# A change to a kernel

A Trainium2 kernel in raw Bass for eight cores. Each change is traced through the code before it is run; then its result is given, and at the end why.

## The inputs

From the reference program:

~~~python
D_MODEL = 2048
BATCH = 8
SEQ = 2048
DEPTH = 1
GRID_W = 64
Q_BLOCK = 128
A_HEADS = 8
A_HEAD_DIM = 64
A_V_DIM = 2 * A_HEAD_DIM
A_WIDTH = A_HEADS * A_V_DIM
B_HEADS = 8
B_KV_HEADS = 2
B_GROUP = B_HEADS // B_KV_HEADS
B_HEAD_DIM = 128
B_WIDTH = B_HEADS * B_HEAD_DIM
ROPE_SECTION = B_HEAD_DIM // 2
ROPE_THETA = 10000.0
N_BRANCHES = 2
IN_SIZES = (
    A_HEADS * 2 * A_HEAD_DIM,
    A_HEADS * 2 * A_HEAD_DIM,
    A_WIDTH,
    A_WIDTH,
    B_HEADS * B_HEAD_DIM,
    B_KV_HEADS * B_HEAD_DIM,
    B_KV_HEADS * B_HEAD_DIM,
    B_WIDTH,
    N_BRANCHES * D_MODEL,
)
IN_COLS = sum(IN_SIZES)
NORM_EPS = 1e-6
def setup_inputs(seed: int = 0) -> dict:
    key = jax.random.key(seed)
    ks = jax.random.split(key, 16)
    f32 = jnp.float32
    def gain(k, n):
        return (jnp.ones((DEPTH, n), f32) + 0.01 * jax.random.normal(k, (DEPTH, n), f32))
    return {
        "x": jax.random.normal(ks[0], (BATCH, SEQ, D_MODEL), f32),
        "norm_g": gain(ks[1], D_MODEL),
        "w_in": jax.random.normal(ks[2], (DEPTH, D_MODEL, IN_COLS), f32) * D_MODEL ** -0.5,
        "a_lambda_q1": 0.1 * jax.random.normal(ks[3], (DEPTH, A_HEAD_DIM), f32),
        "a_lambda_k1": 0.1 * jax.random.normal(ks[4], (DEPTH, A_HEAD_DIM), f32),
        "a_lambda_q2": 0.1 * jax.random.normal(ks[5], (DEPTH, A_HEAD_DIM), f32),
        "a_lambda_k2": 0.1 * jax.random.normal(ks[6], (DEPTH, A_HEAD_DIM), f32),
        "a_subln_g": gain(ks[7], A_V_DIM),
        "b_qnorm_g": gain(ks[8], B_HEAD_DIM),
        "b_knorm_g": gain(ks[9], B_HEAD_DIM),
        "w_proj_a": jax.random.normal(ks[10], (DEPTH, A_WIDTH, D_MODEL), f32) * A_WIDTH ** -0.5,
        "w_proj_b": jax.random.normal(ks[11], (DEPTH, B_WIDTH, D_MODEL), f32) * B_WIDTH ** -0.5,
        "w_out": jax.random.normal(ks[12], (DEPTH, D_MODEL, D_MODEL), f32) * D_MODEL ** -0.5,
        "final_g": jnp.ones((D_MODEL,), f32) + 0.01 * jax.random.normal(ks[13], (D_MODEL,), f32),
    }
~~~

## The kernel

This version passes the check below. Parts that the changes do not touch are left out, as marked.

~~~python
import math
from contextlib import ExitStack
import numpy as np
import concourse.bass as bass
import concourse.mybir as mybir
from concourse.bass_utils import run_bass_kernel_spmd
F32 = mybir.dt.float32
BF16 = mybir.dt.bfloat16
U8 = mybir.dt.uint8
AF = mybir.ActivationFunctionType
ALU = mybir.AluOpType
AX = mybir.AxisListType
S = 2048
D = 2048
KC = 16
NB = 16
BS = 512
# ... lines 18 to 20 left out
GRID_W = 64
NROW = BS // GRID_W
LAM_INIT = 0.8 - 0.6 * math.exp(0.0)
# ... lines 24 to 35 stand in the diff
    def __init__(self, sems, known):
        self.sems = sems
        self.total = {}
        self.value = {}
        self.known = known
    def up(self, name, key, by=1):
        self.total[name] = self.total.get(name, 0) + by
        self.value[(name, key)] = self.total[name]
        return self.sems[name], by
    def of(self, name, key):
        return self.sems[name], (self.known[(name, key)] if self.known else 1)
class Eng:
    def __init__(self, eng):
        self.eng = eng
        self.seen = {}
    def wait_ge(self, sem, value):
        if self.seen.get(id(sem), 0) < value:
            self.seen[id(sem)] = value
            self.eng.wait_ge(sem, value)
def fill_order():
    out = []
    for h in range(8):
        k, q = ("k", "q") if h < 7 else ("kB", "qB")
# ... lines 59 to 67 stand in the diff
        row = [("qB", h, 2), ("pv", J - 2), ("gB", h, 0), ("pv", J - 1), ("qB", h, 3), ("pv", J), ("gB", h, 1),
               ("pv", J + 1), ("qB", h + 1, 0), ("pv", J + 2), ("gB", h, 2), ("pv", J + 3), ("qB", h + 1, 1),
               ("pv", J + 4), ("gB", h, 3), ("pv", J + 5)]
        if h == 0:
            row[3], row[4] = row[4], row[3]
        if h in (1, 2):
            row.insert(3, ("kB", 1, 2 * h - 2))
            row.insert(8, ("kB", 1, 2 * h - 1))
        out.append([x for x in row if x[0] != "qB" or x[1] < 8])
    return [[x for x in row if x] for row in out]
T_EXP, T_MM = 1.22, 0.2157
T_ACT = {"g": 1.86, "gB": 1.86, "kB": 0.6, "qB": 0.6, "n": 0.8, "r": 1.25}
# ... lines 80 to 85 stand in the diff
    order = fill_order()
    for hh, head in enumerate(order):
        branch, h = ("A", hh) if hh < 8 else ("B", hh - 8)
        units = 64 if branch == "A" else 32
# ... lines 90 to 96 stand in the diff
        for u in range(units):
            i = len(rows)
# ... lines 99 to 105 stand in the diff
                                       hh < 7 and (u == units - 1 or pe + T_MM / 2 < total_pe * act / total_act)):
                x, k = steps[at]
                pe += width(x) * T_MM
# ... lines 109 to 111 left out
                else:
                    mine.append((x, k, k + 1))
# ... lines 114 to 119 left out
            assert at == len(steps) or u < units - 1
            parts.append(mine)
    return rows, parts, done, aux
ROWS, PARTS, DONE, AUX = rows_of_program()
NR = len(ROWS)
DONE_ROW = {x: i for i, names in enumerate(DONE) for x in names}
def tile_of(i):
    br, h, u = ROWS[i]
    if br == "A":
        return h * 16 + u // 4, u // 2 % 2, u % 2
    return 128 + h * 16 + u // 2, 0, u % 2
def last_row(T):
    return T * 4 + 3 if T < 128 else 512 + (T - 128) * 2 + 1
def stage0_order():
    out = []
    for nb in range(NB):
        out += [("v0", nb), ("vb", nb)]
        if nb >= 4:
            out.append(("v1", nb - 4))
        if nb in (7, 9, 11, 15):
            out.append(("k", 0, (7, 9, 11, 15).index(nb)))
        if nb in (8, 10, 12):
            out.append(("q", 0, (8, 10, 12).index(nb)))
    return out + [("v1", nb) for nb in range(12, 16)]
def place_banks():
    bank, before = {}, {}
    last = {4: None, 5: None, 6: None}
    free = {4: 0.0, 5: 0.0, 6: 0.0}
# ... lines 148 to 166 stand in the diff
    kp, n = {0: None, 1: None}, 0
    for i in range(NR):
        for x in DONE[i]:
            if x[0] == "pv" and x[1] < 64:
                SQ_BEFORE[("n", x[1])], sq = sq, ("n", x[1])
            elif x[0] in ("kB", "qB"):
                SQ_BEFORE[("r", x)], sq = sq, ("r", x)
                s, n = (n % 2, n + 1) if i >= 544 else (0, 0)
                KP_SLOT[x], KP_BEFORE[x], kp[s] = s, kp[s], x
                assert KP_BEFORE[x] is None or i - DONE_ROW[KP_BEFORE[x]] >= AUX_LAG + 2
            elif x[0] in ("g", "gB"):
                E_BEFORE[x], e = e, x
        for a in AUX[i]:
            if a[0] == "n" or a[1][0] == "kB":
# ... lines 181 to 188 left out
    for half in range(2):
# ... lines 190 to 192 left out
WORDER = weight_order()
WSLOT = {k: i % NW for i, k in enumerate(WORDER)}
N_RING = len([k for k in WORDER if k[0] not in ("ga", "gb", "yz")])
def program(nc, known):
    def din(name, shape):
        return nc.dram_tensor(name, list(shape), F32, kind="ExternalInput").ap()
# ... lines 199 to 208 left out
    cid_d = din("cident", [128, 512])
# ... lines 210 to 216 left out
    up, of = C.up, C.of
    def sb(name, cols, dt=BF16):
        return nc.alloc_sbuf_tensor(name, [128, cols], dt).ap()
    U = [sb("u0", KC * 1024), sb("u1", KC * 1024)]
    U3 = [u.rearrange("p (k s) -> p k s", k=KC) for u in U]
    VR = sb("vr", 9 * 2048)
# ... lines 223 to 233 left out
    CID = sb("cid", 512)
    PCOL = sb("pcol_s", 3, F32)
    ROPE = sb("rope", 256, F32)
    SMALL = sb("small", 64, F32)
    SSQ = sb("ssq", 64, F32)
    ident, ones, swapm, dcorr = (CID[:, i * 128:(i + 1) * 128] for i in range(4))
# ... lines 240 to 244 left out
    SUMS, RCP = SMALL[:, 8:10], SMALL[:, 10:12]
    def asum(T, m, half):
        c = 16 + 4 * (T % 4) + 2 * m + half
        return SMALL[:, c:c + 1]
    def rq(h, t, n=1):
        c = 32 + 16 * (h % 2) + t
        return SMALL[:, c:c + n]
    KX = [[KXR[:, (2 * b + m) * 2048:(2 * b + m + 1) * 2048] for m in range(2)] for b in range(2)]
    QX = [QXR[:, m * 2048:(m + 1) * 2048] for m in range(2)]
    P1 = [P1S[:, i * 2048:(i + 1) * 2048] for i in range(3)]
    P2 = [P2R[:, i * 2048:(i + 1) * 2048] for i in range(2)]
    SG = [P1S[:, 6144 + i * BS:6144 + (i + 1) * BS] for i in range(4)]
    WT = [WTR[:, i * 4096:(i + 1) * 4096].rearrange("p (k q) -> p k q", k=NB) for i in range(3)]
    EM = TMP[:, 0:2048].bitcast(F32)
    RA = TMP[:, 2048:4096].bitcast(F32)
    SQ = TMP[:, 4096:5120].bitcast(BF16)
    RS = TMP[:, 5120:7168].bitcast(F32)
# ... lines 262 to 264 left out
    kT = [KX[0][0], VR[:, 8 * 2048:9 * 2048]]
    WKB1 = P2[0].rearrange("p (k c) -> p k c", k=KC)
    oag = [VR[:, h * 2048:(h + 1) * 2048] for h in range(8)]
    obg = [KX[0][1], KX[1][0], KX[1][1], QX[1], KX[0][0], VB[:, 0:2048], P2[0], P2[1]]
# ... lines 269 to 274 stand in the diff
    WV = [[w.rearrange("p (k c) -> p k c", k=8) for w in ws] for ws in WV]
    WVB = TMP[:, 0:8192].bitcast(BF16).rearrange("p (k c) -> p k c", k=KC)
    mT0 = [WTR[:, c * 1024:(c + 1) * 1024] for c in range(12)] + [P1S[:, c * 1024:(c + 1) * 1024] for c in range(4)]
    sa = [TMP[:, i * 4096:i * 4096 + 2048].bitcast(F32) for i in range(2)]
    sbt = [TMP[:, i * 4096 + 2048:i * 4096 + 4096].bitcast(F32) for i in range(2)]
    WO = [[P1[2], P1S[:, 6144:8192], QX[0], VB[:, 2048:4096]],
          [VR[:, i * 2048:(i + 1) * 2048] for i in range(4)],
# ... lines 282 to 287 left out
    JK = VR[:, 8 * 2048:8 * 2048 + BS]
    PSA = nc.alloc_psum_tensor("psA", [128, 2048], F32).ap()
    PSB = nc.alloc_psum_tensor("psB", [128, 2048], F32).ap()
# ... lines 291 to 296 stand in the diff
        t0 = ts * 128 % 1024
        return (mT0[kc] if ts < 8 else U3[0][:, kc, :])[:, t0:t0 + 128]
    OUT = [(ts, ob) for ob in range(4) for ts in range(LEAD)] + [(ts, ob) for ts in range(LEAD, NB) for ob in range(4)]
    def tensor_program(eng):
        pe = Eng(eng)
        def wait_bank(x):
            b = BEFORE[x]
            if b is None:
                return
            if b[0] in ("v0", "vb"):
                pe.wait_ge(*of("ve", b))
            elif b[0] == "v1":
                pe.wait_ge(*of("vd", b))
            elif b[0] in ("k", "q"):
                pe.wait_ge(*of("kv", b))
            elif b[0] in ("g", "gB"):
                pe.wait_ge(*of("sg", b))
            elif b[0] in ("kB", "qB"):
# ... lines 315 to 320 stand in the diff
                pe.wait_ge(*of("sw", b[1]))
        def project(x, lo, hi):
            key = (x[0], x[1])
            if lo == 0:
                wait_bank(x)
                if key == ("kB", 1):
                    pe.wait_ge(*of("dwx", 0))
                else:
                    pe.wait_ge(*of("dw%d" % WSLOT[key], key))
            w = WKB1 if key == ("kB", 1) else W4[:, WSLOT[key]]
            for kc in range(lo, hi):
                r = eng.matmul(PS[BANK[x]][:, :], lhsT=w[:, kc, :], rhs=u_tokens(kc, x[2] * BS, BS),
# ... lines 333 to 350 stand in the diff
                v = VR4[:, J // 8 + 1, kb, :] if J < 64 else VB4[:, (J - 64) // 32, kb, :]
# ... lines 352 to 358 stand in the diff
            elif x[0] == "vb":
                pe.wait_ge(*of("dvb", 0))
                values(x, lambda kc: WVB[:, kc, :], 256)
            elif x[0] == "v1":
# ... lines 363 to 370 stand in the diff
        pe.wait_ge(*of("dcid", 0))
        def scores_a(i):
            T, m, half = tile_of(i)
            h, t = T // 16, T % 16
            if i >= 2:
                pe.wait_ge(*of("ex", i - 2))
            if h:
                pe.wait_ge(*of("dk1", (1, 32)))
            pe.wait_ge(*of("kv", ("k", h, 3)))
            pe.wait_ge(*of("kv", ("q", h, t // 4)))
# ... lines 381 to 396 left out
        def scores_b(i):
            T, m, half = tile_of(i)
            h, t = (T - 128) // 16, T % 16
            gk = h // 4
            pe.wait_ge(*of("ex", i - 2))
            pe.wait_ge(*of("ro", ("kB", gk, 3)))
            pe.wait_ge(*of("ro", ("qB", h, t // 4)))
# ... lines 404 to 407 left out
        def sums(kind, x):
            wait_bank((kind, x))
            if kind == "n":
                pe.wait_ge(*of("qd", x))
                eng.matmul(PS[BANK[("n", x)]][:, 0:256], lhsT=ones, rhs=SQ[:, 0:256], start=True, stop=True).then_inc(*up("nr", ("n", x)))
            else:
                pe.wait_ge(*of("sq", x))
                if x[0] == "qB":
                    for j in range(4):
                        eng.matmul(PS[BANK[("r", x)]][:, j:j + 1], lhsT=SQ[:, j * 128:(j + 1) * 128], rhs=ones[:, 0:1],
                                   start=True, stop=True)
                else:
                    eng.matmul(PS[BANK[("r", x)]][:, :], lhsT=ones, rhs=SQ, start=True, stop=True)
# ... lines 421 to 426 stand in the diff
            else:
                scores_b(i)
            for x, lo, hi in PARTS[i]:
                if x[0] == "pv":
                    weights_by_values(x[1], lo, hi)
                else:
# ... lines 433 to 438 stand in the diff
            key = (x, half, c)
            if n >= 2:
                pe.wait_ge(*of("gt", (n - 2, x)))
            pe.wait_ge(*of("dw%d" % WSLOT[key], key))
            for kc in range(KC):
                r = eng.matmul(PS[j][:, :], lhsT=W4[:, WSLOT[key], kc, :], rhs=u_tokens(kc, half * 1024 + tb * BS, BS),
                               start=(kc == 0), stop=(kc == KC - 1))
            r.then_inc(*up("pj", (x, n)))
        def branch(n, x):
            half, c, tb = n // 32, n // 2 % 16, n % 2
            j = (0 if n % 2 else 4) + (2 if x == "y" else 3)
            key = ("yz", half, c)
            src, k0 = (oag, 0) if x == "y" else (obg, 8)
            t0 = half * 1024 + tb * BS
            if n >= 2:
                pe.wait_ge(*of("mm", (n - 2, x)))
            if x == "y":
                pe.wait_ge(*of("ep", 63))
            else:
                pe.wait_ge(*of("oc", 127))
            pe.wait_ge(*of("dw%d" % WSLOT[key], key))
            for kc in range(8):
                r = eng.matmul(PS[j][:, :], lhsT=W4[:, WSLOT[key], k0 + kc, :], rhs=src[kc][:, t0:t0 + BS],
                               start=(kc == 0), stop=(kc == 7))
            r.then_inc(*up("pj", (x, n)))
        for j in (4, 5, 6):
            b = BANK_LAST[j]
            if b[0] in ("g", "gB"):
                pe.wait_ge(*of("sg", b))
            elif b[0] in ("n", "r"):
# ... lines 469 to 480 stand in the diff
        for n in range(64):
            if n >= 2:
# ... lines 483 to 486 left out
        for g, (ts, ob) in enumerate(OUT):
            if g < 8:
                pe.wait_ge(*of("mg", 62 + g // 4))
                pe.wait_ge(*of("gt", (62 + g // 4, "gb")))
            else:
                pe.wait_ge(*of("ad", g - 8))
            pe.wait_ge(*of("dwo%d" % ob, 3 if ob == 0 else 0))
            if ts >= 8:
                pe.wait_ge(*of("mg", 63))
# ... lines 496 to 499 left out
    def scalar_program(eng):
        act = Eng(eng)
        act.wait_ge(*of("sm", "prod"))
        eng.activation(out=ev, in_=prod, func=AF.Exp).then_inc(*up("nm", "ev"))
        def norm_x(nb):
            ss, ln, rr = (SSQ[:, k * NB + nb:k * NB + nb + 1] for k in range(3))
# ... lines 506 to 519 stand in the diff
            eng.activation(out=VR4[:, 1:5, nb, :], in_=PS[BANK[("v0", nb)]].rearrange("p (s d) -> p s d", s=4),
                           func=AF.Copy).then_inc(*up("ve", ("v0", nb)))
            act.wait_ge(*of("pj", ("vb", nb)))
            eng.activation(out=VB4[:, :, nb, :], in_=PS[BANK[("vb", nb)]][:, 0:256].rearrange("p (s d) -> p s d", s=2),
                           func=AF.Copy).then_inc(*up("ve", ("vb", nb)))
        def exp_row(i):
            T, m, half = tile_of(i)
            act.wait_ge(*of("sc", i))
            if T >= 128:
                dst, scale = P1[T % 3], rq((T - 128) // 16, T % 16)
                act.wait_ge(*of("rs", ("r", ("qB", (T - 128) // 16, T % 16 // 4))))
# ... lines 531 to 540 stand in the diff
                           accum_out=asum(T, m, half)).then_inc(*up("ex", i))
        def silu_exp(x):
            act.wait_ge(*of("pj", x))
            if E_BEFORE[x] is not None:
                act.wait_ge(*of("sg", E_BEFORE[x]))
            eng.activation(out=EM, in_=PS[BANK[x]][:, :], func=AF.Exp, scale=-1.0).then_inc(*up("em", (x, 0)))
# ... lines 547 to 549 left out
            eng.activation(out=EM, in_=EM, func=AF.Exp, scale=-1.0).then_inc(*up("em", x))
        def square(x):
            act.wait_ge(*of("pj", x))
            act.wait_ge(*of("kp", x))
            if SQ_BEFORE[("r", x)] is not None:
                act.wait_ge(*of("nr", SQ_BEFORE[("r", x)]))
            eng.activation(out=SQ, in_=PS[BANK[x]][:, :], func=AF.Square).then_inc(*up("sq", x))
        def rsqrt_queries(x):
            r4 = rq(x[1], 4 * x[2], 4)
            act.wait_ge(*of("nr", ("r", x)))
            eng.activation(out=r4, in_=PS[BANK[("r", x)]][:, 0:4], func=AF.Ln, bias=128 * EPS).then_inc(*up("ln", ("r", x)))
            act.wait_ge(*of("ln", ("r", x)))
            eng.activation(out=r4, in_=r4, func=AF.Exp, scale=-0.5).then_inc(*up("rs", ("r", x)))
        def rsqrt_of(a):
# ... lines 564 to 566 left out
            if b is not None and b[0] == "n":
                act.wait_ge(*of("ep", b[1]))
# ... lines 569 to 599 left out
        for g, (ts, ob) in enumerate(OUT):
# ... lines 601 to 607 left out
            eng.activation(out=JK, in_=t[:, ob * BS:(ob + 1) * BS], func=AF.Square, accum_out=ss4[:, ob:ob + 1]).then_inc(*up("fn", g))
            if ob == 3:
                ss, ln, rr = (SSQ[:, 32 + 3 * (ts % 8) + k:33 + 3 * (ts % 8) + k] for k in range(3))
                if ts >= 8:
                    act.wait_ge(*of("rd", ts - 8))
                act.wait_ge(*of("fn", g))
                eng.activation(out=JK[:, 0:4], in_=ss4, func=AF.Copy, accum_out=ss).then_inc(*up("fn", ("ss", ts)))
                act.wait_ge(*of("fn", ("ss", ts)))
                eng.activation(out=ln, in_=ss, func=AF.Ln, scale=1.0 / D, bias=EPS).then_inc(*up("fn", ("ln", ts)))
                act.wait_ge(*of("fn", ("ln", ts)))
                eng.activation(out=rr, in_=ln, func=AF.Exp, scale=-0.5).then_inc(*up("fn", ("rr", ts)))
    def vector_program(eng):
# ... lines 620 to 622 left out
        eng.tensor_tensor(out=LPROD, in0=LAMV[:, 0:128], in1=LAMV[:, 128:256], op=ALU.mult).then_inc(*up("sm", "lprod"))
        dve.wait_ge(*of("sm", "lprod"))
        eng.reduce_sum(out=prod, in_=LPROD.rearrange("p (a b) -> p a b", a=2), axis=AX.X).then_inc(*up("sm", "prod"))
        dve.wait_ge(*of("nm", "ev"))
        eng.tensor_tensor(out=lam, in0=SMALL[:, 2:3], in1=SMALL[:, 3:4], op=ALU.subtract).then_inc(*up("sm", "lam"))
        dve.wait_ge(*of("sm", "lam"))
        eng.tensor_scalar(out=neglam, in0=lam, scalar1=LAM_INIT, scalar2=-1.0, op0=ALU.add, op1=ALU.mult).then_inc(*up("sm", "neglam"))
        eng.tensor_scalar(out=sub08, in0=sub_col, scalar1=1.0 - LAM_INIT, scalar2=None, op0=ALU.mult).then_inc(*up("sm", "sub08"))
        def scale_x(nb):
            dve.wait_ge(*of("dng", 0))
# ... lines 633 to 639 stand in the diff
            dve.wait_ge(*of("pj", ("v1", nb)))
            eng.tensor_copy(out=VR4[:, 5:9, nb, :],
                            in_=PS[BANK[("v1", nb)]].rearrange("p (s d) -> p s d", s=4)).then_inc(*up("vd", ("v1", nb)))
        def keys_out(x):
            _, h, tb = x
# ... lines 645 to 649 left out
            r.then_inc(*up("kv", x))
        def queries_out(x):
            _, h, tb = x
            dve.wait_ge(*of("pj", x))
            if h:
                dve.wait_ge(*of("sc", last_row((h - 1) * 16 + 4 * tb + 3)))
            for m in range(2):
# ... lines 657 to 665 stand in the diff
                values_out(nb - 4)
            if nb in (7, 9, 11, 15):
                keys_out(("k", 0, (7, 9, 11, 15).index(nb)))
            if nb in (8, 10, 12):
                queries_out(("q", 0, (8, 10, 12).index(nb)))
        for nb in range(12, 16):
            values_out(nb)
        dve.wait_ge(*of("sm", "sub08"))
        def normalise_a(T):
# ... lines 675 to 677 left out
            dve.wait_ge(*of("ex", i))
            eng.tensor_tensor(out=SUMS, in0=s4[:, :, 0], in1=s4[:, :, 1], op=ALU.add).then_inc(*up("ns", (T, 0)))
            dve.wait_ge(*of("ns", (T, 0)))
            eng.reciprocal(out=RCP, in_=SUMS).then_inc(*up("ns", (T, 1)))
            dve.wait_ge(*of("ns", (T, 1)))
            eng.tensor_scalar(out=P2[T % 2], in0=P2[T % 2], scalar1=RCP[:, 1:2], scalar2=neglam, op0=ALU.mult,
                              op1=ALU.mult).then_inc(*up("ns", (T, 2)))
            eng.tensor_scalar(out=P1[T % 3], in0=P1[T % 3], scalar1=RCP[:, 0:1], scalar2=None, op0=ALU.mult).then_inc(*up("ns", (T, 3)))
            dve.wait_ge(*of("ns", (T, 3)))
            eng.tensor_tensor(out=P1[T % 3], in0=P1[T % 3], in1=P2[T % 2], op=ALU.add).then_inc(*up("wn", T))
        def normalise_b(T):
            i = last_row(T)
            a0 = 16 + 4 * (T % 4)
            dve.wait_ge(*of("ex", i))
            eng.tensor_tensor(out=SUMS[:, 0:1], in0=SMALL[:, a0:a0 + 1], in1=SMALL[:, a0 + 1:a0 + 2], op=ALU.add).then_inc(*up("ns", (T, 0)))
            dve.wait_ge(*of("ns", (T, 0)))
            eng.reciprocal(out=RCP[:, 0:1], in_=SUMS[:, 0:1]).then_inc(*up("ns", (T, 1)))
            dve.wait_ge(*of("ns", (T, 1)))
            eng.tensor_scalar(out=P1[T % 3], in0=P1[T % 3], scalar1=RCP[:, 0:1], scalar2=None, op0=ALU.mult).then_inc(*up("wn", T))
        def output_a(J):
            b = SQ_BEFORE[("n", J)]
            dve.wait_ge(*of("pv", J))
            if J:
                dve.wait_ge(*of("ep", J - 1))
            eng.tensor_copy(out=OT, in_=PS[7][:, 0:256]).then_inc(*up("oc", J))
            dve.wait_ge(*of("oc", J))
            if b is not None:
                dve.wait_ge(*of("nr", b))
            eng.tensor_tensor(out=SQ[:, 0:256], in0=OT, in1=OT, op=ALU.mult).then_inc(*up("qd", J))
        def output_a2(J):
            h, j = J // 8, J % 8
            dve.wait_ge(*of("rs", ("n", J)))
            dve.wait_ge(*of("sg", ("g", h, j // 2)))
            dve.wait_ge(*of("oc", J))
            eng.tensor_tensor(out=OT, in0=OT, in1=RS[:, 0:256], op=ALU.mult).then_inc(*up("rp", ("A", J)))
            dve.wait_ge(*of("rp", ("A", J)))
            eng.scalar_tensor_tensor(out=oag[h][:, j * 256:(j + 1) * 256], in0=OT, scalar=sub08,
                                     in1=SG[j // 2][:, j % 2 * 256:j % 2 * 256 + 256], op0=ALU.mult,
                                     op1=ALU.mult).then_inc(*up("ep", J))
        def output_b(J):
            h, j = (J - 64) // 8, J % 8
            dve.wait_ge(*of("pv", J))
# ... lines 720 to 725 stand in the diff
        def gain_times(x):
            dve.wait_ge(*of("pj", x))
            if KP_BEFORE[x] is not None:
                dve.wait_ge(*of("nr", ("r", KP_BEFORE[x])))
            eng.tensor_scalar(out=KP[KP_SLOT[x]], in0=PS[BANK[x]][:, :], scalar1=gains[x[0]], scalar2=None, op0=ALU.mult).then_inc(*up("kp", x))
        def rope(x):
            kind, h, tb = x
            dst = kT[h] if kind == "kB" else qT
# ... lines 734 to 737 left out
            dve.wait_ge(*of("kp", x))
            for half in range(2):
# ... lines 740 to 746 left out
                eng.tensor_tensor(out=ps[p_, :].rearrange("p (a b) -> p a b", b=64),
                                  in0=ps[p_, :].rearrange("p (a b) -> p a b", b=64), in1=st,
                                  op=ALU.mult).then_inc(*up("rp", (x, 1 + 2 * half)))
                eng.tensor_tensor(out=RA[p_, :].rearrange("p (a b) -> p a b", b=64),
                                  in0=KP[KP_SLOT[x]][p_, :].rearrange("p (a b) -> p a b", b=64), in1=ct,
                                  op=ALU.mult).then_inc(*up("rp", (x, 2 + 2 * half)))
            dve.wait_ge(*of("rp", (x, 4)))
            if kind == "qB":
                dve.wait_ge(*of("sc", last_row((112 if h == 0 else 128 + (h - 1) * 16) + 4 * tb + 3)))
                eng.tensor_tensor(out=dst[:, tb * BS:(tb + 1) * BS], in0=RA, in1=ps, op=ALU.add).then_inc(*up("ro", x))
                return
            eng.tensor_tensor(out=RA, in0=RA, in1=ps, op=ALU.add).then_inc(*up("sw", x))
            dve.wait_ge(*of("sw", x))
# ... lines 760 to 762 left out
            eng.tensor_tensor(out=dst[:, tb * BS:(tb + 1) * BS], in0=RA, in1=RS, op=ALU.mult).then_inc(*up("ro", x))
        def first_after(i):
            for x in DONE[i]:
                if x[0] == "k":
                    keys_out(x)
                elif x[0] == "q":
                    queries_out(x)
                elif x[0] in ("kB", "qB"):
                    gain_times(x)
                elif x[0] == "pv" and x[1] < 64:
                    output_a(x[1])
                elif x[0] == "pv":
                    output_b(x[1])
        def then_after(i):
            for x in DONE[i]:
                if x[0] in ("g", "gB"):
                    silu_end(x)
            for kind, x in AUX[i]:
                if kind == "n":
                    output_a2(x)
# ... lines 783 to 788 stand in the diff
                first_after(i - 1)
            T = tile_of(i)[0]
            if i == last_row(T):
                if T < 128:
# ... lines 793 to 802 stand in the diff
            j = 0 if n % 2 else 4
            dve.wait_ge(*of("gt", (n, "ga")))
            dve.wait_ge(*of("pj", ("y", n)))
            eng.tensor_tensor(out=sa[n % 2], in0=PS[j + 2][:, :], in1=sa[n % 2], op=ALU.mult).then_inc(*up("mm", (n, "y")))
            dve.wait_ge(*of("gt", (n, "gb")))
            dve.wait_ge(*of("pj", ("z", n)))
            eng.tensor_tensor(out=sbt[n % 2], in0=PS[j + 3][:, :], in1=sbt[n % 2], op=ALU.mult).then_inc(*up("mm", (n, "z")))
            dve.wait_ge(*of("mm", (n, "z")))
            dst = (mT0[c] if half == 0 else U3[0][:, c, :])[:, tb * BS:(tb + 1) * BS]
            eng.tensor_tensor(out=dst, in0=sa[n % 2], in1=sbt[n % 2], op=ALU.add).then_inc(*up("mg", n))
        def finish_tile(ts):
# ... lines 814 to 817 left out
            for half in range(2):
                c_ = slice(half * 1024, half * 1024 + 1024)
                r = eng.scalar_tensor_tensor(out=t[:, c_], in0=t[:, c_], scalar=rr, in1=FG[:, c_], op0=ALU.mult, op1=ALU.mult)
                r.then_inc(*up("rd", (ts, 0) if half == 0 else ts))
        for g, (ts, ob) in enumerate(OUT):
# ... lines 823 to 825 left out
            eng.tensor_tensor(out=t[:, ob * BS:(ob + 1) * BS], in0=PS[(g + 4) % 8][:, :], in1=t[:, ob * BS:(ob + 1) * BS],
                              op=ALU.add).then_inc(*up("ad", g))
# ... lines 828 to 830 left out
    def gpsimd_program(eng):
        pool = Eng(eng)
        def ring(i):
            key = WORDER[i]
            slot = i % NW
            if i in (2, 3):
                pool.wait_ge(*of("pj", ("v0", NB - 1)))
# ... lines 838 to 845 left out
            elif key[0] in ("ga", "gb"):
                src = win_d[CHUNK[key[0]] + key[2]]
            else:
                src = win_d[CHUNK[key[0]] + key[1]]
            eng.dma_start(out=WR[:, slot * 2048:(slot + 1) * 2048], in_=src).then_inc(*up("dw%d" % slot, key, 16))
        def values_weights(hf, q):
            src = wv_d[hf][:, q * 2048:(q + 1) * 2048].rearrange("p (k c) -> p k c", k=4)
            eng.dma_start(out=WV[hf][q // 2][:, q % 2 * 4:q % 2 * 4 + 4, :], in_=src).then_inc(*up("dv%d" % hf, q, 16))
# ... lines 854 to 859 stand in the diff
        for q in range(4):
            pool.wait_ge(*of("xb", q))
            values_weights(1, q)
        pool.wait_ge(*of("xb", 4))
# ... lines 864 to 870 stand in the diff
        pool.wait_ge(*of("mz", ("k", 1)))
        for m in range(2):
# ... lines 873 to 876 left out
        pool.wait_ge(*of("pj", ("v1", NB - 1)))
        for m in range(2):
            eng.memset(KX[1][m][64:128, :], 0.0).then_inc(*up("mz", ("k1", m)))
        pool.wait_ge(*of("mz", ("k1", 1)))
        for m in range(2):
            positions(KX[1][m], kaug_d, "dk1", m)
        for i in range(4, len(WORDER)):
            ring(i)
            if WORDER[i] == ("gB", 0):
                pool.wait_ge(*of("wn", 127))
                eng.dma_start(out=P2[0], in_=win_d[CHUNK["kB"] + 1]).then_inc(*up("dwx", 0, 16))
# ... lines 888 to 892 left out
        eng.dma_start(out=VR[:, 0:8192], in_=wout_d[1]).then_inc(*up("dwo1", 0, 16))
        eng.dma_start(out=VR[:, 8192:16384], in_=wout_d[2]).then_inc(*up("dwo2", 0, 16))
        eng.dma_start(out=KXR, in_=wout_d[3]).then_inc(*up("dwo3", 0, 16))
    def sync_program(eng):
        sp = Eng(eng)
        eng.dma_start(out=PCOL[:, :], in_=pcol_d[:, :]).then_inc(*up("dc0", 0, 16))
        eng.dma_start(out=LAMV, in_=lamv_d[:, :]).then_inc(*up("dc1", 0, 16))
        eng.dma_start(out=xs[0], in_=x_d[0:128, :]).then_inc(*up("dx0", 0, 16))
        eng.dma_start(out=NG, in_=ng_d[:, :]).then_inc(*up("dng", 0, 16))
# ... lines 902 to 920 stand in the diff
        for ts in range(4):
            x_tile(ts)
        sp.wait_ge(*of("pj", ("z", 63)))
        for ts in range(4, NX):
            x_tile(ts)
        sp.wait_ge(*of("mg", 63))
        eng.dma_start(out=FG, in_=fg_d[:, :]).then_inc(*up("dfg", 0, 16))
        for ts in range(NB):
            rows_ = slice(ts * 128, (ts + 1) * 128)
            if ts == NB - 1:
                sp.wait_ge(*of("rd", (ts, 0)))
                eng.dma_start(out=out_d[rows_, 0:1024], in_=xh[ts % NX][:, 0:1024]).then_inc(*up("do%d" % (ts % NX), (ts, 0), 16))
                sp.wait_ge(*of("rd", ts))
                eng.dma_start(out=out_d[rows_, 1024:2048], in_=xh[ts % NX][:, 1024:2048]).then_inc(*up("dlast", 0, 16))
                continue
            sp.wait_ge(*of("rd", ts))
            eng.dma_start(out=out_d[rows_, :], in_=xh[ts % NX]).then_inc(*up("do%d" % (ts % NX), ts, 16))
            if ts + NX < NB:
                sp.wait_ge(*of("do%d" % (ts % NX), ts))
                x_tile(ts + NX)
        for ts in range(NB - NX, NB - 1):
            sp.wait_ge(*of("do%d" % (ts % NX), ts))
        sp.wait_ge(*of("do%d" % ((NB - 1) % NX), (NB - 1, 0)))
        sp.wait_ge(*of("dlast", 0))
# ... lines 945 to 958 left out
def make_consts(S):
    ident = np.eye(128, dtype=np.float32)
# ... lines 961 to 973 left out
    rows = np.arange(32, dtype=np.float32)
# ... lines 975 to 1024 left out
def kernel(x, norm_g, w_in, a_lambda_q1, a_lambda_k1, a_lambda_q2, a_lambda_k2, a_subln_g, b_qnorm_g,
           b_knorm_g, w_proj_a, w_proj_b, w_out, final_g):
    x = np.asarray(x)
    B, S, _ = x.shape
# ... lines 1029 to 1036 left out
~~~

## The check

Each version is built for the chip and then run in the instruction-level simulator with its race detector on. The run must end, and the outputs must be finite and agree with the reference within bounds. A version can fail by a data race, a semaphore race, a deadlock, NaN or inf, wrong values, a read of memory that it has not written, or a refusal by the build. The simulator fills memory that was never written with NaN and refuses most reads of bytes that still belong to an earlier tile.

## Change 1, to the kernel above

~~~diff
--- before.py
+++ after.py
@@ -24,12 +24,13 @@
 NW = 4
 NX = 7
 LEAD = 7
+T_TR = 0.63
 CHUNK = {"q": 0, "k": 8, "g": 16, "qB": 24, "kB": 32, "gB": 34, "ga": 42, "gb": 58}
 SEMS = ("pj", "sc", "pv", "nr", "ot",
         "nm", "ve", "ex", "em", "sq", "ln", "rs", "gt", "fn",
-        "sm", "xb", "vd", "kv", "ns", "wn", "sg", "oc", "qd", "ep", "kp", "rp", "sw", "ro", "mm", "mg", "ad", "rd", "mz",
+        "sm", "xb", "vd", "kv", "ns", "wn", "sg", "oc", "qd", "ep", "kp", "rp", "sw", "ro", "mm", "mg", "ad", "rd", "mz", "xt", "ud", "ua",
         "dc0", "dc1", "dng", "drope", "dcid", "dv0", "dv1", "dvb", "daug", "dk1", "dwx", "dfg", "dlast",
-        "dt0", "dt1", "dt2") \
+        "tr", "tv") \
     + tuple(f"dw{i}" for i in range(NW)) + tuple(f"dx{i}" for i in range(NX)) + tuple(f"do{i}" for i in range(NX)) \
     + tuple(f"dwo{i}" for i in range(4))
 class Counts:
@@ -59,9 +60,11 @@
         n = h + 1 if h < 7 else 0
         prev = [("pv", 8 * (h - 1) + j) if h else None for j in (6, 7)]
         pv = [("pv", 8 * h + j) for j in range(6)]
-        row = [("q", h, 3), prev[0], (k, n, 0), prev[1], ("g", h, 0), (k, n, 1), pv[0], (k, n, 2), pv[1],
-                    ("g", h, 1), pv[2], (k, n, 3), pv[3], (q, n, 0), ("g", h, 2), pv[4], (q, n, 1), pv[5],
-                    (q, n, 2), ("g", h, 3)]
+        late = [(q, n, 0), pv[3]] if h < 7 else [pv[3], (q, n, 0)]
+        last = [(q, n, 2), pv[5]] if h < 7 else [pv[5], (q, n, 2)]
+        row = [("q", h, 3), prev[0], (k, n, 0), ("g", h, 0), prev[1], (k, n, 1), pv[0], (k, n, 2), pv[1],
+                    ("g", h, 1), pv[2], (k, n, 3), *late, ("g", h, 2), pv[4], (q, n, 1),
+                    *last, ("g", h, 3)]
         out.append([x for x in row if x != ("qB", 0, 2)])
     for h in range(8):
         J = 64 + 8 * h
@@ -80,6 +83,12 @@
 AUX_LAG = 3
 def width(x):
     return 0.5 if x[0] == "pv" else 1.0
+def turn_row(T, c):
+    return 4 * T + 7 + c if T < 128 else 512 + 2 * (T - 128) + 4 + c
+TURN = [[] for _ in range(768 + 12)]
+for T_ in range(256):
+    for c_ in range(2):
+        TURN[turn_row(T_, c_)].append((T_, c_))
 def rows_of_program():
     rows, parts = [], []
     done, aux = [[] for _ in range(768 + 12)], [[] for _ in range(768 + 12)]
@@ -90,7 +99,7 @@
         steps = [(x, k) for x in head for k in range(16)]
         total_act = units * T_EXP + sum(T_ACT.get(x[0], T_ACT["n"] if x[0] == "pv" and x[1] < 64 else 0.0)
                                         + (T_ACT["r"] if x[0] in ("kB", "qB") else 0.0) for x in head)
-        total_pe = units * 2 * T_MM + sum(width(x) * T_MM for x, k in steps)
+        total_pe = units * 2 * T_MM + T_TR * sum(len(TURN[len(rows) + u]) for u in range(units)) + sum(width(x) * T_MM for x, k in steps)
         quarters = [(n, k) for n, x in enumerate(head) for k in ((8, 16) if x[0] == "pv" else (4, 8, 12, 16))]
         act = pe = 0.0
         at = 0
@@ -99,7 +108,7 @@
             rows.append((branch, h, u))
             act += T_EXP + sum(T_ACT.get(x[0], 0.0) for x in (done[i - 1] if i else []))
             act += sum(T_ACT[a[0]] for a in (aux[i - 1] if i else []))
-            pe += 2 * T_MM
+            pe += 2 * T_MM + T_TR * len(TURN[i])
             mine = []
             goal = (u + 1) * len(quarters) // units
             while at < len(steps) and (at < 16 * quarters[goal - 1][0] + quarters[goal - 1][1] if goal and hh >= 7 else
@@ -148,19 +157,33 @@
     for n, x in enumerate(stage0_order()):
         b = 4 + n % 3
         bank[x], before[x], last[b] = b, last[b], x
-    def take(x, until):
-        b = min(free, key=lambda j: (free[j], j))
+    def take(x, until, row):
+        closed = [j for j in free if not (last[j] in DONE_ROW and DONE_ROW[last[j]] > row)]
+        b = min(closed, key=lambda j: (free[j], j))
         bank[x], before[x], last[b], free[b] = b, last[b], x, until
+    waiting = []
     for i in range(NR):
         for x, lo, hi in PARTS[i]:
             if x[0] != "pv" and lo == 0:
-                take(x, DONE_ROW[x] + (3.0 if x[0][0] == "g" else 2.0))
+                take(x, DONE_ROW[x] + (3.0 if x[0][0] == "g" else 2.0), i)
         for kind, x in AUX[i]:
-            take((kind, x), i + (1.3 if kind == "r" and x[0] == "qB" else 1.7))
+            take((kind, x), i + (1.3 if kind == "r" and x[0] == "qB" else 1.7), i)
             if kind == "r":
-                take(("w", x), i + 3.2)
+                take(("w", x), i + 3.2, i)
+        waiting += TURN[i]
+        TURN[i] = []
+        while waiting and min([free[j] for j in free if not (last[j] in DONE_ROW and DONE_ROW[last[j]] > i)] + [9e9]) <= i:
+            T, c = waiting.pop(0)
+            TURN[i].append((T, c))
+            take(("t", T, c), i + 1.2, i)
+    assert not waiting
     return bank, before, last
 BANK, BEFORE, BANK_LAST = place_banks()
+TURN_AT = {t: i for i, ts in enumerate(TURN) for t in ts}
+for i_ in range(NR):
+    for x_, lo_, hi_ in PARTS[i_]:
+        if x_[0] == "pv" and lo_ == 0:
+            assert TURN_AT[2 * x_[1] + 1, 1] < i_
 SQ_BEFORE, RS_BEFORE, E_BEFORE, KP_BEFORE, KP_SLOT = {}, {}, {}, {}, {}
 def chain_uses():
     sq = rs = e = None
@@ -269,6 +292,7 @@
     xs = [WTR[:, i * 4096:(i + 1) * 4096].bitcast(F32) for i in range(2)]
     xb = P1[0:2]
     NG = P2R.bitcast(F32)
+    JX = VR[:, 0:2048]
     LAMV = ROPE
     LPROD = TMP[:, 8192:8704].bitcast(F32)
     WV = [[WR[:, 4096:8192], P1S[:, 4096:8192]], [KXR[:, 4096:8192], WTR[:, 8192:12288]]]
@@ -291,6 +315,8 @@
     PS = [(PSA if j < 4 else PSB)[:, (j % 4) * 512:(j % 4 + 1) * 512] for j in range(8)]
     def pair(i):
         return PSA[:, (i % 2) * 1024:(i % 2 + 1) * 1024]
+    def turn_bank(T, c):
+        return PS[2 * (T - 254) + c if T >= 254 else BANK[("t", T, c)]][:, :].bitcast(BF16)
     def u_tokens(kc, t0, n):
         return U3[t0 // 1024][:, kc, t0 % 1024:t0 % 1024 + n]
     def m_of(ts, kc):
@@ -315,6 +341,8 @@
                 pe.wait_ge(*of("sq", b))
             elif b[0] in ("n", "r"):
                 pe.wait_ge(*of("ln", b))
+            elif b[0] == "t":
+                pe.wait_ge(*of("tv", b))
             elif b[1][0] == "qB":
                 pe.wait_ge(*of("ro", b[1]))
             else:
@@ -333,18 +361,32 @@
                                start=(kc == 0), stop=(kc == KC - 1))
             if hi == KC:
                 r.then_inc(*up("pj", x))
+        def wait_tile(nb):
+            pe.wait_ge(*of("ud", nb))
+            pe.wait_ge(*of("ua", nb))
+        def transposes(nb):
+            pe.wait_ge(*of("dcid", 0))
+            pe.wait_ge(*of("xb", nb))
+            if nb >= 2:
+                pe.wait_ge(*of("ud", nb - 2))
+                pe.wait_ge(*of("ua", nb - 2))
+            for kc in range(KC):
+                bank = PS[2 * (nb % 2) + kc // 8][:, :].bitcast(BF16)
+                r = eng.transpose(bank[:, kc % 8 * 128:(kc % 8 + 1) * 128], xb[nb % 2][:, kc * 128:(kc + 1) * 128], ident)
+                if kc % 8 == 7:
+                    r.then_inc(*up("xt", (nb, kc // 8)))
         def values(x, w, n):
             wait_bank(x)
             nb = x[1]
-            pe.wait_ge(*of("dt%d" % (nb % 2), ("x", nb)))
+            wait_tile(nb)
             for kc in range(KC):
                 r = eng.matmul(PS[BANK[x]][:, 0:n], lhsT=u_tokens(kc, nb * 128, 128), rhs=w(kc),
                                start=(kc == 0), stop=(kc == KC - 1))
             r.then_inc(*up("pj", x))
         def weights_by_values(J, lo, hi):
             if lo == 0:
-                pe.wait_ge(*of("dt%d" % (2 * J % 3), 2 * J))
-                pe.wait_ge(*of("dt%d" % ((2 * J + 1) % 3), 2 * J + 1))
+                pe.wait_ge(*of("tv", ("t", 2 * J, 1)))
+                pe.wait_ge(*of("tv", ("t", 2 * J + 1, 1)))
                 if J:
                     pe.wait_ge(*of("oc", J - 1))
             for kb in range(lo, hi):
@@ -352,7 +394,10 @@
                 r = eng.matmul(PS[7][:, 0:256], lhsT=v, rhs=WT[J % 3][:, kb, :], start=(kb == 0), stop=(kb == NB - 1))
             if hi == NB:
                 r.then_inc(*up("pv", J))
+        transposes(0)
         for x in stage0_order():
+            if x[0] == "v0" and x[1] + 1 < NB:
+                transposes(x[1] + 1)
             if x[0] == "v0":
                 pe.wait_ge(*of("dv0", 3))
                 values(x, lambda kc: WV[0][kc // 8][:, kc % 8, :], 512)
@@ -363,8 +408,8 @@
                 pe.wait_ge(*of("dv1", 3))
                 values(x, lambda kc: WV[1][kc // 8][:, kc % 8, :], 512)
             else:
-                pe.wait_ge(*of("dt0", ("x", 4 * x[2] + 2)))
-                pe.wait_ge(*of("dt1", ("x", 4 * x[2] + 3)))
+                wait_tile(4 * x[2] + 2)
+                wait_tile(4 * x[2] + 3)
                 project(x, 0, KC)
         pe.wait_ge(*of("nm", (NB - 1, 0)))
         pe.wait_ge(*of("daug", (("k", 1), 32)))
@@ -421,6 +466,15 @@
                 wait_bank(("w", x))
                 pe.wait_ge(*of("kp", x))
                 eng.matmul(PS[BANK[("w", x)]][:, :], lhsT=swapm, rhs=KP[KP_SLOT[x]], start=True, stop=True).then_inc(*up("nr", ("r", x)))
+        def turn(T, c):
+            x = ("t", T, c)
+            if T < 254:
+                wait_bank(x)
+            pe.wait_ge(*of("wn", T))
+            for k in range(8):
+                kb = 8 * c + k
+                r = eng.transpose(turn_bank(T, c)[:, k * 128:(k + 1) * 128], P1[T % 3][:, kb * 128:(kb + 1) * 128], ident)
+            r.then_inc(*up("tr", x))
         for i in range(NR):
             if i < 512:
                 scores_a(i)
@@ -433,6 +487,8 @@
                     project(x, lo, hi)
             for kind, x in AUX[i]:
                 sums(kind, x)
+            for T, c in TURN[i]:
+                turn(T, c)
         def gate(n, x):
             half, c, tb = n // 32, n // 2 % 16, n % 2
             j = (0 if n % 2 else 4) + (x == "gb")
@@ -469,12 +525,20 @@
                 pe.wait_ge(*of("ln", b))
             elif b[0] == "w":
                 pe.wait_ge(*of("ro", b[1]))
+            elif b[0] == "t":
+                pe.wait_ge(*of("tv", b))
             else:
                 pe.wait_ge(*of("sq", b))
         gate(0, "ga")
         weights_by_values(126, 0, NB)
+        pe.wait_ge(*of("ex", NR - 2))
+        turn(254, 0)
+        turn(254, 1)
         gate(0, "gb")
         pe.wait_ge(*of("ex", NR - 1))
+        turn(255, 0)
+        turn(255, 1)
+        pe.wait_ge(*of("tv", ("t", 254, 1)))
         gate(1, "ga")
         weights_by_values(127, 0, NB)
         gate(1, "gb")
@@ -506,14 +570,21 @@
             act.wait_ge(*of("dx%d" % (nb % 2), nb))
             if nb:
                 act.wait_ge(*of("nm", (nb - 1, 0)))
-            eng.activation(out=PSA, in_=xs[nb % 2], func=AF.Square, accum_out=ss).then_inc(*up("nm", (nb, 0)))
+            eng.activation(out=JX, in_=xs[nb % 2], func=AF.Square, accum_out=ss).then_inc(*up("nm", (nb, 0)))
             act.wait_ge(*of("nm", (nb, 0)))
             eng.activation(out=ln, in_=ss, func=AF.Ln, scale=1.0 / D, bias=EPS).then_inc(*up("nm", (nb, 1)))
             act.wait_ge(*of("nm", (nb, 1)))
             eng.activation(out=rr, in_=ln, func=AF.Exp, scale=-0.5).then_inc(*up("nm", (nb, 2)))
+        def half_out(nb):
+            act.wait_ge(*of("xt", (nb, 1)))
+            eng.activation(out=U3[nb // 8][:, 8:16, nb % 8 * 128:(nb % 8 + 1) * 128], in_=PS[2 * (nb % 2) + 1][:, :].bitcast(BF16).rearrange(
+                "p (k s) -> p k s", k=8), func=AF.Copy).then_inc(*up("ua", nb))
         norm_x(0)
+        half_out(0)
         norm_x(1)
         for nb in range(NB):
+            if nb + 1 < NB:
+                half_out(nb + 1)
             if nb + 2 < NB:
                 norm_x(nb + 2)
             act.wait_ge(*of("pj", ("v0", nb)))
@@ -531,10 +602,9 @@
             else:
                 dst, scale = (P2[T % 2] if m else P1[T % 3]), float(2.0 ** (-(T // 16 + 1)))
             if m == 0 and half == 0 and T >= 3:
-                act.wait_ge(*of("dt%d" % (T % 3), T - 3))
+                act.wait_ge(*of("tr", ("t", T - 3, 1)))
             if m == 0 and half == 0 and T < 3:
-                act.wait_ge(*of("dt0", ("x", 14)))
-                act.wait_ge(*of("dt1", ("x", 15)))
+                act.wait_ge(*of("xt", (NB - 1, 1)))
             if m == 1 and half == 0 and T >= 2:
                 act.wait_ge(*of("wn", T - 2))
             eng.activation(out=dst[:, half * 1024:(half + 1) * 1024], in_=pair(i), func=AF.Exp, scale=scale,
@@ -633,7 +703,7 @@
             dve.wait_ge(*of("dx%d" % (nb % 2), nb))
             dve.wait_ge(*of("nm", (nb, 2)))
             if nb >= 2:
-                dve.wait_ge(*of("dt%d" % (nb % 2), ("x", nb - 2)))
+                dve.wait_ge(*of("xt", (nb - 2, 1)))
             eng.scalar_tensor_tensor(out=xb[nb % 2], in0=xs[nb % 2], scalar=SSQ[:, 2 * NB + nb:2 * NB + nb + 1], in1=NG,
                                      op0=ALU.mult, op1=ALU.mult).then_inc(*up("xb", nb))
         def values_out(nb):
@@ -657,9 +727,16 @@
                 r = eng.tensor_scalar(out=QX[m][0:64, tb * BS:(tb + 1) * BS], in0=PS[BANK[x]][64 * m:64 * m + 64, :],
                                       scalar1=float(2.0 ** (h - 2)), scalar2=None, op0=ALU.mult)
             r.then_inc(*up("kv", x))
+        def half_out(nb):
+            dve.wait_ge(*of("xt", (nb, 0)))
+            eng.tensor_copy(out=U3[nb // 8][:, 0:8, nb % 8 * 128:(nb % 8 + 1) * 128], in_=PS[2 * (nb % 2)][:, :].bitcast(BF16).rearrange(
+                "p (k s) -> p k s", k=8)).then_inc(*up("ud", nb))
         scale_x(0)
+        half_out(0)
         scale_x(1)
         for nb in range(NB):
+            if nb + 1 < NB:
+                half_out(nb + 1)
             if nb + 2 < NB:
                 scale_x(nb + 2)
             if nb >= 4:
@@ -720,6 +797,13 @@
             dve.wait_ge(*of("sg", ("gB", h, j // 2)))
             eng.tensor_tensor(out=obg[h][:, j * 256:(j + 1) * 256], in0=PS[7][:, 0:256],
                               in1=SG[j // 2][:, j % 2 * 256:j % 2 * 256 + 256], op=ALU.mult).then_inc(*up("oc", J))
+        def turn_out(T, c):
+            J = T // 2
+            if J >= 3:
+                dve.wait_ge(*of("pv", J - 3))
+            dve.wait_ge(*of("tr", ("t", T, c)))
+            eng.tensor_copy(out=WT[J % 3][:, 8 * c:8 * c + 8, T % 2 * 128:T % 2 * 128 + 128],
+                            in_=turn_bank(T, c).rearrange("p (k q) -> p k q", k=8)).then_inc(*up("tv", ("t", T, c)))
         def silu_end(x):
             dve.wait_ge(*of("em", x))
             eng.tensor_tensor(out=SG[x[2]], in0=PS[BANK[x]][:, :], in1=EM, op=ALU.mult).then_inc(*up("sg", x))
@@ -783,6 +867,9 @@
                 else:
                     rope(x)
         for i in range(NR):
+            if i >= 1:
+                for T, c in TURN[i - 1]:
+                    turn_out(T, c)
             if i >= 2:
                 then_after(i - 2)
             if i >= 1:
@@ -793,10 +880,15 @@
                     normalise_a(T)
                 else:
                     normalise_b(T)
+        for T, c in TURN[NR - 1]:
+            turn_out(T, c)
         then_after(NR - 2)
         first_after(NR - 1)
         then_after(NR - 1)
         output_b(126)
+        for T in (254, 255):
+            turn_out(T, 0)
+            turn_out(T, 1)
         output_b(127)
         for n in range(64):
             half, c, tb = n // 32, n // 2 % 16, n % 2
@@ -854,6 +946,7 @@
         def positions(dst, src, sem, key):
             for r0 in (0, 32):
                 eng.dma_start(out=dst[64 + r0:68 + r0, :], in_=src[r0:r0 + 4, :]).then_inc(*up(sem, (key, r0), 16))
+        eng.dma_start(out=CID, in_=cid_d[:, :]).then_inc(*up("dcid", 0, 16))
         for q in range(4):
             values_weights(0, q)
         eng.dma_start(out=TMP[:, 0:8192].bitcast(BF16), in_=wvb_d[:, :]).then_inc(*up("dvb", 0, 16))
@@ -864,7 +957,6 @@
         ring(0)
         pool.wait_ge(*of("xb", 5))
         ring(1)
-        eng.dma_start(out=CID, in_=cid_d[:, :]).then_inc(*up("dcid", 0, 16))
         for m in range(2):
             eng.memset(QX[m][64:128, :], 0.0).then_inc(*up("mz", ("q", m)))
             eng.memset(KX[0][m][64:128, :], 0.0).then_inc(*up("mz", ("k", m)))
@@ -902,19 +994,10 @@
         eng.dma_start(out=xs[1], in_=x_d[128:256, :]).then_inc(*up("dx1", 1, 16))
         for nb in range(NB):
             sp.wait_ge(*of("xb", nb))
-            eng.dma_start_transpose(out=U3[nb // 8][:, :, nb % 8 * 128:(nb % 8 + 1) * 128],
-                                    in_=xb[nb % 2]).then_inc(*up("dt%d" % (nb % 2), ("x", nb), 16))
             if nb + 2 < NB:
                 eng.dma_start(out=xs[nb % 2], in_=x_d[(nb + 2) * 128:(nb + 3) * 128, :]).then_inc(*up("dx%d" % (nb % 2), nb + 2, 16))
         sp.wait_ge(*of("sm", "prod"))
         eng.dma_start(out=ROPE, in_=crope_d[:, :]).then_inc(*up("drope", 0, 16))
-        for T in range(256):
-            J = T // 2
-            if J >= 3:
-                sp.wait_ge(*of("pv", J - 3))
-            sp.wait_ge(*of("wn", T))
-            eng.dma_start_transpose(out=WT[J % 3][:, :, T % 2 * 128:T % 2 * 128 + 128],
-                                    in_=P1[T % 3]).then_inc(*up("dt%d" % (T % 3), T, 16))
         def x_tile(ts):
             eng.dma_start(out=xh[ts % NX], in_=x_d[ts * 128:(ts + 1) * 128, :]).then_inc(*up("dx%d" % (ts % NX), ("E", ts), 16))
         sp.wait_ge(*of("pj", ("gb", 63)))
~~~

### Trace

1. Hunks in order.
 - Constants: `T_TR`; semaphores `xt ud ua tr tv` in, `dt0..dt2` out.
 - `fill_order`: branch A items reordered around `g`, `late`, `last`.
 - `turn_row`/`TURN`: a table of half-tile transposes (T, c) per row; `rows_of_program` charges them to PE time.
 - `place_banks`: `take` gains `row`; turns queue in `waiting` and take banks 4 to 6; `assert not waiting`; `TURN_AT` assertion.
 - `JX`: junk output in VR columns 0:2048. `turn_bank`: bf16 view of a bank, banks 0 to 3 for T 254 and 255.
 - PE: `transposes`, `wait_tile`, `turn`, tail turns. ACT and DVE: `half_out`. DVE: `turn_out`. ACT and DVE waits on `dt*` become `tr`/`xt`.
 - Pool: the CID load moves first. SP: both DMA transposes go.

2. Stage 0, trip 0. PE runs `transposes(0)` after `dcid` and `xb` 0, filling banks 0 and 1; `xt` reaches 1, then 2. DVE copies bank 0 to U chunks 0:8 (`ud` 1), ACT bank 1 to chunks 8:16 (`ua` 1). `values` waits for both. Tile 2 returns to banks 0 and 1 and waits `ud`/`ua` of tile 0. A bank holds 8 x 128 bf16 = 2048 bytes, exactly one. The Trainium skill says a transpose writes the input dtype uncast to PSUM, and pairs of aligned 2-byte elements land in place; unit step and even runs satisfy that.

3. Does stage 0 deadlock? Middle trip nb = 7: PE issues `transposes(8)` before `values(("v0", 7))`; it needs `xb` 8, which DVE makes in trip 6, and `ud`/`ua` 6. ACT `half_out(8)` needs only that transpose, then `norm_x(9)` and the wait on v0 7. DVE does `half_out(8)`, `scale_x(9)`, `values_out(3)`, `keys_out`. Every wait points to an earlier item. In the last trip `nb + 1 < NB` stops both half copies. PE has passed `wait_tile(15)` before `scores_a(0)`, so banks 0 to 3 are empty by then.

4. `JX` is slot 0 of VR. Values go to `VR4[:, 1:5]` and `5:9`, and `oag[0]` is written by `output_a2` long after the last Square. No other early user of slot 0 is printed. The removed SP wait on `pv` J-3 reappears in `turn_out`; the P1 reuse wait becomes `of("tr", ("t", T - 3, 1))`; `xb` reuse becomes `xt`. Each of `xt`, `tr`, `tv`, `ud`, `ua` is raised by one engine only, so its counts cannot mix.

5. `turn_row`: in branch A tile T has rows 4T to 4T+3 and turns at 4T+7 and 4T+8, so one turn per two rows. In branch B the tile has two rows, and the turns sit at 512+2(T-128)+4 and +5, so one turn every row. T 127 gives 515 and 516; T 128 gives 516 and 517. T 253 gives 766 and 767; T 254 and 255 fall at 768 to 771, outside `range(NR)` with NR = 768, and the tail handles them in banks 0 to 3. The table has 780 entries, so indices fit.

6. Do three banks suffice for one turn per row? A turn takes a bank when `min(...) <= i` and sets `free` to i + 1.2, so another turn can have that bank only at i + 2. Projections and sums do not wait for `free`; they take the smallest closed one. In branch A per 64 rows: twelve projections of about 6 to 7 bank-rows (76), eight `n` at 2 (16), 32 turns at 2 (64): 156 of 192. That fits.

7. Branch B, ordinary head: 8 projections of 4 quarters and 8 `pv` of 2 make 48 quarters over 32 rows. `goal = (u + 1) * len(quarters) // units` starts a projection at rows 0, 4, 8, ... and ends it two rows later. `qB` holds its bank until start+4, `gB` until start+5. Each `qB` also causes `r` (i + 1.3) and `w` (i + 3.2). The lines filling `AUX` are left out; `AUX_LAG` = 3 suggests start+5, and step 9 does not depend on it.

8. Eight rows by hand with a queue standing, banks X, Y, Z, from row 8 with X 8.2, Y 8.2, Z 9:
 - row 8: `qB` takes X (free 12); no turn, since 8.2 > 8.
 - row 9: turns in Y and Z (10.2). Row 10: none. Row 11: turns in Y and Z (12.2).
 - row 12: `gB` takes X (17); no turn.
 - row 13: `r` takes Y (14.3), `w` takes Z (16.2); X is open until row 14. No turn.
 - row 14: none. Row 15: turn in Y (16.2).
 - row 16: `qB` takes Y, and the pattern repeats from the same relative state.
 Five turns are placed while eight arrive.

9. Could another phase save it? Per eight rows there are 24 bank-rows. `qB` 4, `gB` 5, `r` 2 and `w` 4 use 15 before a turn may follow. Even if all four are preceded by a turn cut to one row, 4 + 2(n - 4) + 15 <= 24 gives n = 6. One non-turn take cutting short another saves about a row, still below eight. Heads 1 and 2 add `kB` projections, which worsens it. Head 7 loses two projections, too little to drain the backlog.

10. Consequence: over heads 0 to 7 of B (256 rows) the backlog grows by about three per eight rows, to tens of half-tiles. `waiting` gets no rows after 767, and the loop is followed by `assert not waiting`. It runs at `BANK, BEFORE, BANK_LAST = place_banks()`, at module level, before any instruction is emitted. Were it absent, `assert TURN_AT[2 * x_[1] + 1, 1] < i_` would also be in danger: nominal slack in B is about four rows (j = 0 ready at relative row 7, `pv` starting at 11), used up early in the branch.

11. Remaining places. `turn_out` for J in A at row 8J+8 wants `pv` J-3; for example j = 3 at row 32 wants pv0, which ends near row 22. The tail turns 254 and 255 wait `ex` NR-2 and NR-1 before using banks 0 to 3, and `gate(1, "ga")` follows a `tv` wait on 254. `output_b(126)` precedes the tail `turn_out` on DVE, and PE issues `weights_by_values(126)` before those turns, so that order agrees.

12. Weighing: the synchronisation of the new transposes closes wherever printed. The bank plan does not: branch B asks one turn per row of three banks that also carry projections and sums, and the schedule is computed deterministically. The forecast is a refusal while building, at `assert not waiting`. The remaining doubt is the unprinted `AUX` placement and the signs of tuning in `fill_order`.

Verdict before the run: the build refuses it (chance of passing: 17 in 100).

### Result

The version was refused by the build.

~~~text
AssertionError: 
  line 181, in <module>: BANK, BEFORE, BANK_LAST = place_banks()
  line 179, in place_banks: assert not waiting
~~~

## Trying a fix

Step 10 found it: `assert not waiting` fires in `place_banks` because branch B asks banks 4 to 6 for a half-tile every row. The repair tried here supplies other banks: the score pair of that row, before its scores, with the copy on ScalarE.

~~~diff
--- before.py
+++ after.py
@@ -31,5 +31,5 @@
         "sm", "xb", "vd", "kv", "ns", "wn", "sg", "oc", "qd", "ep", "kp", "rp", "sw", "ro", "mm", "mg", "ad", "rd", "mz", "xt", "ud", "ua",
         "dc0", "dc1", "dng", "drope", "dcid", "dv0", "dv1", "dvb", "daug", "dk1", "dwx", "dfg", "dlast",
-        "tr", "tv") \
+        "tr", "tv", "ta") \
     + tuple(f"dw{i}" for i in range(NW)) + tuple(f"dx{i}" for i in range(NX)) + tuple(f"do{i}" for i in range(NX)) \
     + tuple(f"dwo{i}" for i in range(4))
@@ -162,5 +162,4 @@
         b = min(closed, key=lambda j: (free[j], j))
         bank[x], before[x], last[b], free[b] = b, last[b], x, until
-    waiting = []
     for i in range(NR):
         for x, lo, hi in PARTS[i]:
@@ -171,11 +170,5 @@
             if kind == "r":
                 take(("w", x), i + 3.2, i)
-        waiting += TURN[i]
-        TURN[i] = []
-        while waiting and min([free[j] for j in free if not (last[j] in DONE_ROW and DONE_ROW[last[j]] > i)] + [9e9]) <= i:
-            T, c = waiting.pop(0)
-            TURN[i].append((T, c))
-            take(("t", T, c), i + 1.2, i)
-    assert not waiting
+        assert len({c for T, c in TURN[i]}) == len(TURN[i])
     return bank, before, last
 BANK, BEFORE, BANK_LAST = place_banks()
@@ -317,5 +310,5 @@
         return PSA[:, (i % 2) * 1024:(i % 2 + 1) * 1024]
     def turn_bank(T, c):
-        return PS[2 * (T - 254) + c if T >= 254 else BANK[("t", T, c)]][:, :].bitcast(BF16)
+        return PS[2 * (T - 254 if T >= 254 else turn_row(T, c) % 2) + c][:, :].bitcast(BF16)
     def u_tokens(kc, t0, n):
         return U3[t0 // 1024][:, kc, t0 % 1024:t0 % 1024 + n]
@@ -386,6 +379,6 @@
         def weights_by_values(J, lo, hi):
             if lo == 0:
-                pe.wait_ge(*of("tv", ("t", 2 * J, 1)))
-                pe.wait_ge(*of("tv", ("t", 2 * J + 1, 1)))
+                for T in (2 * J, 2 * J + 1):
+                    pe.wait_ge(*of("tv" if T >= 254 else "ta", ("t", T, 1)))
                 if J:
                     pe.wait_ge(*of("oc", J - 1))
@@ -469,6 +462,4 @@
         def turn(T, c):
             x = ("t", T, c)
-            if T < 254:
-                wait_bank(x)
             pe.wait_ge(*of("wn", T))
             for k in range(8):
@@ -477,4 +468,10 @@
             r.then_inc(*up("tr", x))
         for i in range(NR):
+            if TURN[i]:
+                pe.wait_ge(*of("ex", i - 2))
+            for T, c in TURN[i]:
+                turn(T, c)
+            for T, c in TURN[i]:
+                pe.wait_ge(*of("ta", ("t", T, c)))
             if i < 512:
                 scores_a(i)
@@ -488,6 +485,4 @@
             for kind, x in AUX[i]:
                 sums(kind, x)
-            for T, c in TURN[i]:
-                turn(T, c)
         def gate(n, x):
             half, c, tb = n // 32, n // 2 % 16, n % 2
@@ -595,4 +590,12 @@
                            func=AF.Copy).then_inc(*up("ve", ("vb", nb)))
         def exp_row(i):
+            for R, c in TURN[i]:
+                J = R // 2
+                if J >= 3:
+                    act.wait_ge(*of("pv", J - 3))
+                act.wait_ge(*of("tr", ("t", R, c)))
+                eng.activation(out=WT[J % 3][:, 8 * c:8 * c + 8, R % 2 * 128:R % 2 * 128 + 128],
+                               in_=turn_bank(R, c).rearrange("p (k q) -> p k q", k=8),
+                               func=AF.Copy).then_inc(*up("ta", ("t", R, c)))
             T, m, half = tile_of(i)
             act.wait_ge(*of("sc", i))
@@ -868,7 +871,4 @@
                     rope(x)
         for i in range(NR):
-            if i >= 1:
-                for T, c in TURN[i - 1]:
-                    turn_out(T, c)
             if i >= 2:
                 then_after(i - 2)
@@ -881,6 +881,4 @@
                 else:
                     normalise_b(T)
-        for T, c in TURN[NR - 1]:
-            turn_out(T, c)
         then_after(NR - 2)
         first_after(NR - 1)
~~~

Every turn keeps its row from `turn_row`; `ex` i-2 frees the pair, and scores wait for `ta`. At row 516 the two turns use different banks. `pv` J-3 ends before each turn row by count, and VectorE no longer waits on turns inside the row loop. The new risk is a cycle through the unprinted ScalarE loop, since a row's scores now need the previous ScalarE row finished; a stage 0 fault may also have been hidden. Chance of passing: 70 in 100.

The patched version passed the check.

The run confirms that the build now finishes and the program passes in the simulator; it was not run on a chip. The patch cures the fault: the turns no longer draw on banks 4 to 6, so no queue is left to empty, and its assertion went with it. It gives up the change's bank plan, the VectorE copies in the row loop, and the overlap of a row's scores with its transpose and copy. The branches for `b[0] == "t"` are now dead and could go.

## Why change 1 failed

A planner that places an item only when a bank is open must find, by the last row, an open bank for every item. The test `free <= i` after `i + 1.2` keeps a bank from the next half-tile for two rows, and projections and sums take the same three banks without queueing. Before the change nothing of this competed: `dma_start_transpose` wrote `WT` straight from `P1`, with no PSUM bank, so banks 4 to 6 carried only projections and sums.

On a chip. The build refuses this version, so no program exists and nothing reaches a chip.

The trace in hindsight. The forecast was right, by the right cause. Steps 6 and 8 to 10 decided it. Steps 7 and 8 put `r` and `w` at start+5 as a guess, because the lines filling `AUX` are left out. Step 9's "saves about a row" and "too little to drain the backlog" are estimates, and the backlog size in step 10 was not printed by any run. The result settles that the queue does not empty. Step 10's second worry, the `TURN_AT` assertion, was never reached in the failing version; in the patched version it stands and holds, with the turns back at their `turn_row` rows.

To carry over. When a build-time planner gives a new user a share of a few banks, add up the rows each user holds, rounded as its own test rounds them (`i + 1.2` against `<= i` costs two rows), in the phase where requests come fastest and at the last row before the queue must be empty.
